# A change to a kernel

A Trainium2 kernel in Tile. Each change is traced through the code before it is run; then its result is given, and at the end why.

## The inputs

From the reference program:

~~~python
D_MODEL = 1024
BATCH = 1
SEQ = 256
DEPTH = 2
HGRN_WIDTH = D_MODEL // 2
HGRN_HEAD_DIM = 128
HGRN_HEADS = HGRN_WIDTH // HGRN_HEAD_DIM
HGRN_CHUNK = 64
HGRN_PROJ = 4 * HGRN_WIDTH
RWKV_WIDTH = D_MODEL // 2
RWKV_HEAD_DIM = 64
RWKV_HEADS = RWKV_WIDTH // RWKV_HEAD_DIM
RWKV_DECAY_LORA = 64
RWKV_AAA_LORA = 64
RWKV_GATE_LORA = 128
RWKV_LN_EPS = 64e-5
RWKV_PROJ = 3 * RWKV_WIDTH + RWKV_DECAY_LORA + RWKV_AAA_LORA + RWKV_GATE_LORA
AR_PROJ = HGRN_PROJ + RWKV_PROJ
ATTN_HEADS = 8
ATTN_HEAD_DIM = D_MODEL // ATTN_HEADS
MOBA_BLOCK = 256
MOBA_TOPK = 3
MOBA_QCHUNK = 64
ROPE_THETA = 10000.0
D_FF = 4 * D_MODEL
PLE_DIM = 256
N_EVEN = (DEPTH + 1) // 2
N_ODD = DEPTH // 2
NORM_EPS = 1e-6
DEPTH_2 = 1
CHUNK = 64
D_MIX = D_MODEL
C_CONV = D_MIX // 4
CONV_WIDTH = 31
N_HEADS = 8
HEAD_DIM = 64
D_ATT = N_HEADS * HEAD_DIM
D_Q_LAT = 256
D_KV_LAT = 128
IDX_HEADS = 8
IDX_DIM = 64
TOPK_MAX = 256
Q_BLOCK = 128
C_POOL = D_MIX // 4
POOL_WINDOWS = (2, 4, 8, 16)
N_GROUPS = 4
def setup_inputs(seed=0):
    out = dict(first_inputs(seed))
    for name, value in second_inputs(seed + 1).items():
        if name != "x":
            out[name + "_2"] = value
    return out
def setup_inputs(seed=0):
    import zlib
    import numpy as np
    out = dict(_drawn_inputs(seed))
    spreads = {}
    factors = {'hgrn_lb': 3.672,
     'hgrn_onorm': 2.802,
     'rwkv_w2': 8.0,
     'rwkv_a2': 3.958,
     'rwkv_kk': 8.0,
     'rwkv_ka': 2.883,
     'rwkv_ln_w': 3.048,
     'rwkv_ln_b': 6.899,
     'q_norm': 8.0,
     'k_norm': 8.0,
     'norm1_g_2': 8.0,
     'conv_b_2': 8.0,
     'conv_ln_g_2': 8.0,
     'conv_ln_b_2': 8.0,
     'q_norm_g_2': 8.0,
     'kv_norm_g_2': 8.0,
     'w_uq_2': 3.973,
     'w_uk_2': 3.839,
     'pool_scale_2': 7.923,
     'norm2_g_2': 6.173,
     'router_g_b_2': 8.0,
     'router_e_b_2': 8.0}
    for name, (base, spread) in spreads.items():
        noise = np.random.default_rng([zlib.crc32(name.encode()), seed]).standard_normal(out[name].shape)
        drawn = base * np.exp(spread * noise) if base else spread * noise
        out[name] = jnp.asarray(drawn.astype(out[name].dtype))
    for name, factor in factors.items():
        out[name] = (out[name] * factor).astype(out[name].dtype)
    return out
~~~

## The kernel

This version passes the check below. Parts that the changes do not touch are left out, as marked.

~~~python
from contextlib import ExitStack, nullcontext
import numpy as np
import concourse.bass as bass
import concourse.tile as tile
from concourse import mybir
from concourse._compat import with_exitstack
F32 = mybir.dt.float32
F32R = mybir.dt.float32r
U8 = mybir.dt.uint8
BF16 = mybir.dt.bfloat16
I32 = mybir.dt.int32
AF = mybir.ActivationFunctionType
ALU = mybir.AluOpType
AX = mybir.AxisListType
PSUM = bass.MemoryType.PSUM
S = 256
D = 1024
KT = 8
EPS = 1e-6
BIG = -1e30
# ... lines 21 to 27 stand in the diff
COLS = {}
def _layout_cols():
    o = 0
    for name, n in (("attn_norm0", 8), ("attn_norm1", 8), ("mlp_norm0", 8), ("mlp_norm1", 8), ("mu", 14),
                    ("w0", 4), ("a0", 4), ("k_k", 4), ("k_a", 4), ("r_k", 4), ("lb", 12), ("norm1_g", 8),
                    ("norm2_g", 8), ("cq_g", 2), ("conv_k", 62), ("conv_b", 2), ("conv_ln_g", 2),
                    ("conv_ln_b", 2), ("pool_scale", 2), ("c", 8), ("ln_w", 4), ("ln_b", 4), ("onorm", 4),
                    ("pidx", 1), ("cup", 7), ("clow", 2), ("mod_b", 48)):
        COLS[name] = (o, n)
        o += n
# ... lines 38 to 40 left out
def tile_body(ctx, tc, a, out, stop=None, dbg=None):
    nc = tc.nc
    V, A, G, T = nc.vector, nc.scalar, nc.gpsimd, nc.tensor
    mult, add, sub, amax = ALU.mult, ALU.add, ALU.subtract, ALU.max
    const = ctx.enter_context(tc.tile_pool(name="const", bufs=1))
    keep = ctx.enter_context(tc.tile_pool(name="keep", bufs=1))
    wpool = []
    wsp = []
    mp = []
    last = [None]
    w0 = ctx.enter_context(tc.tile_pool(name="w0", bufs=1))
    pa = ctx.enter_context(tc.tile_pool(name="pa", bufs=4, space=PSUM))
    ppool = []
    def psa():
        return pa.tile([128, 512], F32, name="acc")
# ... lines 56 to 60 left out
        if dbg is not None and name in dbg:
# ... lines 62 to 64 left out
    x = keep.tile([128, 2, D], F32, name="x")
    for tb in range(2):
        nc.sync.dma_start(x[:, tb, :], a["x"][tb * 128:(tb + 1) * 128, :])
    tshift = w0.tile([128, 8, 128], F32, name="tshift", tag="aTh", padded_shape=[128, 16, 128])
# ... lines 69 to 71 left out
    ident = const.tile([128, 128], F32, name="ident")
    V.tensor_scalar(ident, tshift[:, 0, :], cols[:, COLS["pidx"][0]:COLS["pidx"][0] + 1], None, op0=ALU.is_equal)
    ones = const.tile([128, 1], F32, name="ones")
    G.memset(ones, 1.0)
    mhalf = const.tile([128, 16], F32, name="mhalf")
    G.memset(mhalf, -0.5)
    def col(name, i=0, n=1):
        o, _ = COLS[name]
        return cols[:, o + i:o + i + n]
    def row_bcast(pool, name, src, n, eng=None):
        t = pool.tile([128, n], F32, name=name)
        (eng or nc.scalar).dma_start(t, src.partition_broadcast(128))
        return t
    def slab(src, k, n):
        t = wpool[-1].tile([128, k, n], F32, name="w", tag="w", padded_shape=[128, 2048 // n, n])
        last[0] = nc.sync.dma_start(t, src.rearrange("(k p) n -> p k n", p=128))
        return t
    def split_tile(src, k, n, eng=None):
        t = wsp[-1].tile([128, 2, k, n], F32R, name="s", tag="s", padded_shape=[128, 2, 1024 // n, n])
        hi, lo = t[:, 0], t[:, 1]
        A.copy(hi, src)
        (eng or V).tensor_tensor(lo, src, hi, sub)
        return hi, lo
    def split_rows(src, k, n, eng=None):
# ... lines 96 to 98 left out
        for k0 in range(0, k, kk):
            hi, lo = split_tile(t[:, k0:k0 + kk, :], kk, n, eng)
            res += [(hi[:, i, :], lo[:, i, :]) for i in range(kk)]
        return res
    def split_cols(src, n, eng=None):
        t = slab(src, KT, n)
        return [split_tile(t[:, :, c:c + 128], KT, 128, eng) for c in range(0, n, 128)]
    def mm3(p, lhs, rhs, start, stop):
        T.matmul(p, lhs[0], rhs[0], start=start, stop=False)
        T.matmul(p, lhs[1], rhs[0], start=False, stop=False)
        T.matmul(p, lhs[0], rhs[1], start=False, stop=stop)
    def split(dst, i, src, scale=None, bias=None):
        if scale is None:
            A.copy(dst[0], src)
            V.tensor_tensor(dst[1], src, dst[0], sub)
        else:
            A.activation(dst[0], src, AF.Copy, scale=scale)
            V.scalar_tensor_tensor(dst[1], src, scale, dst[0], op0=mult, op1=sub)
    def pair(name):
        return (w0.tile([128, KT, S], F32R, name=name + "h"), w0.tile([128, KT, S], F32R, name=name + "l"))
    def rsqrt_small(outap, inap, scale, eps):
        n = inap.shape[-1]
        G.tensor_scalar(outap, inap, scale, eps, op0=mult, op1=add)
        G.tensor_tensor(outap, outap, mhalf[:, :n], ALU.pow)
    def token_rstd(name):
        ss = w0.tile([128, 2, 2], F32, name="ss", bufs=2)
        rs = keep.tile([128, 2], F32, name=name)
        def part(h):
            for tb in range(2):
                junk = w0.tile([128, 512], BF16, name="junk", bufs=2)
                A.activation(junk, x[:, tb, h * 512:(h + 1) * 512], AF.Square, accum_out=ss[:, h, tb:tb + 1])
        def finish():
            G.tensor_tensor(ss[:, 0], ss[:, 0], ss[:, 1], add)
            rsqrt_small(rs, ss[:, 0], 1.0 / D, EPS)
            return rs, ss[:, 0]
        return part, finish
    def full_rstd(name):
        part, finish = token_rstd(name)
        part(0)
        part(1)
        return finish()
    def transpose_tokens(src, dst, kts, evac):
        for k0 in range(0, len(kts), 2):
            p = psb()
            for i, kt in enumerate(kts[k0:k0 + 2]):
                for tb in range(2):
                    T.transpose(p[:, i * 256 + tb * 128:i * 256 + tb * 128 + 128], src(tb, kt), ident)
            for i, kt in enumerate(kts[k0:k0 + 2]):
# ... lines 147 to 149 left out
    def scaled(i, dst, src, s):
        if i % 2:
            A.activation(dst, src, AF.Copy, scale=s)
        else:
            V.tensor_scalar(dst, src, s, None, op0=mult)
    def plain(i, dst, src):
        if i % 2:
            A.copy(dst, src)
        else:
            V.tensor_copy(dst, src)
# ... lines 160 to 169 left out
    def mm_feat(p, w, act, nk, col0, m=128):
        for k in range(nk):
            T.matmul(p, w[:, k, col0:col0 + m], act[:, k, :], start=(k == 0), stop=(k == nk - 1))
    def mm_feat3(p, w, act, nk):
        for k in range(nk):
            mm3(p, (w[0][:, k, :], w[1][:, k, :]), (act[0][:, k, :], act[1][:, k, :]), k == 0, k == nk - 1)
    def dense_tok(act, nkt, src, ncol, consume, steps=None, mid=None):
        ak = act if callable(act) else lambda i, k, t: act[i][:, k, t]
        for h in range(ncol // 512):
            acc = [psa(), psa()]
            for k0 in range(0, nkt, 4):
                w = split_rows(src[k0 * 128:(k0 + 4) * 128, h * 512:(h + 1) * 512], 4, 512)
                for k in range(k0, k0 + 4):
                    for tb in range(2):
                        ts = slice(tb * 128, tb * 128 + 128)
                        mm3(acc[tb], (ak(0, k, ts), ak(1, k, ts)), w[k - k0], k == 0, k == nkt - 1)
# ... lines 186 to 189 left out
            for tb in range(2):
                consume(tb, h, acc[tb])
    def residual(tb, h, p):
        xs = x[:, tb, h * 512:(h + 1) * 512]
        V.tensor_tensor(xs, xs, p, add)
    def out2(yT, consume, mid):
        acc = [[psa() for tb in range(2)] for h in range(2)]
        def rows(w, h, ks, tbs=range(2)):
            for tb in tbs:
                ts = slice(tb * 128, tb * 128 + 128)
                for k in ks:
                    mm3(acc[h][tb], (yT[0][:, KORD[k], ts], yT[1][:, KORD[k], ts]), w[k % 4], k == 0, k == KT - 1)
# ... lines 202 to 206 left out
        for h in range(2):
            for tb in range(2):
                rows(w[h], h, (6, 7), [tb])
                consume(tb, h, acc[h][tb])
# ... lines 211 to 213 left out
    A.activation(cond, col("c", 0, 8), AF.Tanh, scale=0.5)
    V.scalar_tensor_tensor(cond, cond, 1.0, col("c", 0, 8), op0=add, op1=mult)
    V.tensor_scalar(cond, cond, 0.5, None, op0=mult)
    mc = keep.tile([128, 3, 4, 4], F32, name="mc")
    mcf = mc.rearrange("p g (s h) i -> p (g s) (h i)", s=2)
    def modulation():
        for g in range(3):
            acc = mp[-1].tile([128, 2048], F32, name="macc")
            for k in range(KT):
                w = wm.tile([128, 2048], F32, name="wm", tag="w")
                with tc.issue_after(last[0].ins):
                    nc.sync.dma_start(w, a["mod_w"][k * 128:(k + 1) * 128, g * 2048:(g + 1) * 2048])
                for q in range(4):
                    ac, wq = acc[:, q * 512:(q + 1) * 512], w[:, q * 512:(q + 1) * 512]
# ... lines 228 to 234 left out
            for q in range(4):
                T.matmul(p[32 * q:32 * q + 32, :], ones.to_broadcast([128, 32]), acc[:, q * 512:(q + 1) * 512],
                         start=True, stop=True)
            t = mp[-1].tile([128, 512], F32, name="mrow")
            A.copy(t, p)
            p = psf()
            for i in range(4):
                T.transpose(p[:, i * 128:(i + 1) * 128], t[:, i * 128:(i + 1) * 128], ident)
# ... lines 243 to 245 left out
    def mixer0():
        es = ctx.enter_context(ExitStack())
        R = es.enter_context(tc.tile_pool(name="R0", bufs=1))
        RW = es.enter_context(tc.tile_pool(name="R0w", bufs=2))
# ... lines 250 to 258 left out
        def t2(shape, name):
            return RW.tile(shape, F32, name=name, tag="t2", bufs=5)
        rs, _ = full_rstd("rs0")
        xn = [r4([128, D], f"xn{tb}") for tb in range(2)]
        for tb in range(2):
            V.tensor_scalar(xn[tb], x[:, tb, :], rs[:, tb:tb + 1], None, op0=mult)
# ... lines 265 to 295 left out
        V.tensor_scalar(hw0, col("w0", 0, 8), 0.5, None, op0=mult)
# ... lines 297 to 310 left out
        def tick(n=1):
            for _ in range(n):
                while fills and next(fills[0], fills) is fills:
                    fills.pop(0)
        def proj(c0, use, eng=(None, None), steps=0):
            t = slab(a["w_in_ar"][:, c0:c0 + 256], KT, 256)
            for i in range(2):
                w = split_tile(t[:, :, i * 128:(i + 1) * 128], KT, 128, eng[i])
                p = psa()[:, 0:256]
                mm_feat3(p, w, hT, KT)
                use(i, p)
                tick(steps)
        def shifted(dst, p, t):
            e = RW.tile([128, S + 1], F32, name="ext")
            G.memset(e[:, 0:1], 0.0)
            A.activation(e[:, 1:S + 1], p, AF.Copy, scale=col("mu", t))
# ... lines 327 to 330 left out
        proj(3584, lambda i, p: shifted((wa, gd)[i], p, i))
        A.activation(wa[0:64, :], wa[0:64, :], AF.Tanh)
        A.activation(gd, gd, AF.Tanh, scale=0.5)
        V.tensor_scalar(gd, gd, 0.5, 0.5, op0=mult, op1=add)
# ... lines 335 to 362 left out
        A.activation(Lc, Lc, AF.Exp, scale=-1.0)
# ... lines 364 to 384 left out
        V.tensor_scalar(ta, ta, 0.5, 0.5, op0=mult, op1=add)
# ... lines 386 to 461 left out
        def pairs():
            for b in range(2):
# ... lines 464 to 474 left out
                for j in range(4):
# ... lines 476 to 484 left out
                    for h in range(2):
                        hs = slice(j * 128 + h * 64, j * 128 + h * 64 + 64)
# ... lines 487 to 503 left out
        def levels():
            def first(l, b, hh):
# ... lines 506 to 512 left out
            def then(l, o, Wm):
                hs = slice(o, o + 4)
# ... lines 515 to 523 left out
            last = None
            for l in range(4, 7):
                for b in range(2):
                    for hh in range(2):
# ... lines 528 to 530 left out
                        last = g
# ... lines 532 to 537 left out
        def chain():
            SAs = [t2([128, 512], f"SA{b}") for b in range(2)]
            def inner(b):
                ps = psb()
                for h in range(8):
                    hs = slice(h * 64, h * 64 + 64)
# ... lines 544 to 553 left out
            for h in range(2):
                hs = slice(h * 64, h * 64 + 64)
# ... lines 556 to 565 left out
            for b in range(2):
                py = psb()
                for j in range(4):
# ... lines 569 to 571 left out
                    for h in range(2 * j, 2 * j + 2):
                        hs = slice(h * 64, h * 64 + 64)
# ... lines 574 to 606 left out
        A.activation(hE, hE, AF.Exp, scale=-1.0)
        A.activation(n1, hE, AF.Ln, bias=1.0)
# ... lines 609 to 681 left out
        for b in range(2):
            p = psa()
            for h in range(4):
                hs = slice(h * 128, h * 128 + 128)
# ... lines 686 to 714 left out
    def ffn(l, every, xf, mid):
        es = ExitStack()
        mp.append(es.enter_context(tc.tile_pool(name="mp", bufs=1, reuse_waits="tile")))
        xT, half, finish = xf
        half(1)
        rs, _ = finish()
        rs2 = keep.tile([128, 2], F32, name=f"rsf2{l}")
        G.tensor_tensor(rs2, rs, rs, mult)
        acc = [[psa() for h in range(2)] for tb in range(2)]
# ... lines 724 to 739 left out
        def down(j):
            if j % 2 == 0:
                for i, w in enumerate(split_rows(a["w_down"][l][j * 128:(j + 2) * 128, :], 2, 1024)):
                    wd[j + i] = w
            w, (uh, ul) = wd.pop(j), us.pop(j)
            for tb in range(2):
                ts = slice(tb * 128, tb * 128 + 128)
                for h in range(2):
                    hs = slice(h * 512, h * 512 + 512)
                    mm3(acc[tb][h], (uh[:, ts], ul[:, ts]), (w[0][:, hs], w[1][:, hs]), j == 0, j == 31)
        def finish_half(h):
            w = split_rows(a["w_down"][l][28 * 128:32 * 128, h * 512:(h + 1) * 512], 4, 512)
            for j in range(28, 32):
                uh, ul = us[j]
                for tb in range(2):
                    ts = slice(tb * 128, tb * 128 + 128)
                    mm3(acc[tb][h], (uh[:, ts], ul[:, ts]), w[j - 28], False, j == 31)
                if h and j == 29:
                    mid()
            for tb in range(2):
                xs = x[:, tb, h * 512:(h + 1) * 512]
                V.scalar_tensor_tensor(xs, acc[tb][h], rs2[:, tb:tb + 1], xs, op0=mult, op1=add)
# ... lines 762 to 776 left out
    def ple_rows(l):
        pT = work.tile([128, 2, S], F32, name="pT")
        nc.sync.dma_start(pT, a["pT"][l].rearrange("(k p) t -> p k t", p=128))
        w = slab(a["ple_proj"][l], 2, D)
        gr = work.tile([128, D], F32, name="rowb", bufs=1)
        nc.sync.dma_start(gr, a["ple_norm"][l].partition_broadcast(128))
        pg = work.tile([128, 2, D], F32, name="pg", bufs=1)
        ss = work.tile([128, 2, 2], F32, name="pss")
        rh = keep.tile([128, 2], F32, name=f"rh{l}")
        for tb in range(2):
            for h in range(2):
# ... lines 788 to 791 left out
                junk = work.tile([128, 512], BF16, name="junk2")
                A.activation(junk, p, AF.Square, accum_out=ss[:, tb, h:h + 1])
                V.tensor_tensor(pg[:, tb, h * 512:(h + 1) * 512], p, gr[:, h * 512:(h + 1) * 512], mult)
        G.tensor_tensor(rh, ss[:, :, 0], ss[:, :, 1], add)
        rsqrt_small(rh, rh, 1.0 / D, EPS)
        G.tensor_scalar(rh, rh, 0.5, None, op0=mult)
        return pg, rh
    def ple(l, rows, xf, mid):
        pg, rh = rows
        xT, half, _ = xf
        half(1)
        def gate(tb, h, p):
            th = work.tile([128, 512], F32, name="th")
            A.activation(th, p, AF.Tanh, scale=0.5)
            V.scalar_tensor_tensor(th, th, 1.0, pg[:, tb, h * 512:(h + 1) * 512], op0=add, op1=mult)
            xs = x[:, tb, h * 512:(h + 1) * 512]
            V.scalar_tensor_tensor(xs, th, rh[:, tb:tb + 1], xs, op0=mult, op1=add)
        dense_tok(xT, KT, a["ple_gate"][l], D, gate, mid=mid)
    def attention(oT, xf):
        es = ctx.enter_context(ExitStack())
        R = es.enter_context(tc.tile_pool(name="R1", bufs=1, reuse_waits="tile"))
        RW = es.enter_context(tc.tile_pool(name="R1w", bufs=3, reuse_waits="tile"))
# ... lines 814 to 827 left out
        xT, half, finish = xf
        half(1)
        rs, ss = finish()
        epsx = R.tile([128, 2], F32, name="epsx")
        G.tensor_scalar(epsx, ss, EPS / D, EPS * EPS, op0=mult, op1=add)
        v = R.tile([128, 2, D], F32, name="v")
        qk = {}
        rr = R.tile([128, 2, 2, 8], F32, name="rr")
        def usev(tb, h, p):
            A.activation(v[:, tb, h * 512:(h + 1) * 512], p, AF.Copy, scale=rs[:, tb:tb + 1])
        def useqk(m, half):
            def use(tb, _, p):
                r = rr[:, m, tb, 4 * half:4 * half + 4]
                for h in range(4):
                    junk = RW.tile([128, 128], BF16, name="junk")
                    A.activation(junk, p[:, h * 128:(h + 1) * 128], AF.Square, accum_out=r[:, h:h + 1])
                G.tensor_scalar(r, r, 1.0 / 128, epsx[:, tb:tb + 1], op0=mult, op1=add)
                G.tensor_tensor(r, r, mhalf[:, 0:4], ALU.pow)
                d = qk[m, tb, half] = R.tile([128, 512], F32, name="qk", bufs=8)
                t = RW.tile([128, 512], F32, name="sq", bufs=2)
# ... lines 848 to 861 left out
        def turned(h):
            p = psb()
            for m in range(2):
                for tb in range(2):
                    T.transpose(p[:, m * 256 + tb * 128:m * 256 + tb * 128 + 128],
                                qk[m, tb, h // 4][:, h % 4 * 128:h % 4 * 128 + 128], ident)
            t = RW.tile([128, 512], F32, name="qkT")
            A.copy(t, p)
            state[h] = t
        def probs(h):
# ... lines 872 to 876 left out
            e = state[h] = RW.tile([128, 384], F32, name="e", bufs=4)
            st = RW.tile([128, 12], F32, name="ast", bufs=4)
# ... lines 879 to 885 left out
            A.activation(e[:, 0:128], e[:, 0:128], AF.Exp, scale=r[:, 0:1], bias=st[:, 4:5], accum_out=st[:, 6:7])
            A.activation(e[:, 128:256], e[:, 128:256], AF.Exp, scale=r[:, 1:2], bias=st[:, 5:6], accum_out=st[:, 7:8])
            A.activation(e[:, 256:384], p[:, 256:384], AF.Exp, scale=r[:, 1:2], bias=st[:, 5:6], accum_out=st[:, 8:9])
# ... lines 889 to 892 left out
        def probs_turned(h):
            e = state[h]
            p = psb()
            for i, o in enumerate((0, 2, 1)):
                T.transpose(p[:, i * 128:(i + 1) * 128], e[:, o * 128:(o + 1) * 128], ident)
            eT = state[h] = RW.tile([128, 384], F32, name="eT", bufs=8)
            A.copy(eT, p[:, 0:384])
        def values(h):
            hs, eT = slice(h * 128, h * 128 + 128), state[h]
            p = psb()
            T.matmul(p[:, 0:256], v[:, 0, hs], eT[:, 0:256], start=True, stop=True)
            T.matmul(p[:, 128:256], v[:, 1, hs], eT[:, 256:384], start=False, stop=True, skip_group_check=True)
# ... lines 905 to 927 left out
        dense_tok(xT, KT, a["w_qkv"][:, 2048:3072], D, usev, steps=at_steps(plan))
        return es, at_steps({i: [(values, 4 + i)] for i in range(4)})
    def mod_gate(t, c, halves=(0, 1)):
        for h in halves:
            p = psf()
            for i in range(4):
                T.matmul(p[:, i * 128:(i + 1) * 128], mcf[:, c, 4 * h + i:4 * h + i + 1].to_broadcast([128, 128]),
                         ident, start=True, stop=True)
            A.copy(t[:, h * 512:(h + 1) * 512], p)
    def second(R, mcf, yT, rsx, consts):
        es = ctx.enter_context(ExitStack())
        R2 = es.enter_context(tc.tile_pool(name="R2", bufs=1))
        RW = es.enter_context(tc.tile_pool(name="R2w", bufs=2))
        def t2(shape, name):
            return R2.tile(shape, F32, name=name, tag="t2", bufs=9)
        def tcv(name):
            return R2.tile([128, 2, S], F32, name=name, tag="cv", bufs=2)
        gs = R2.tile([128, 8], F32, name="gs")
        V.scalar_tensor_tensor(gs, mcf[:, 1, :], 1.0, col("norm1_g", 0, 8), op0=add, op1=mult)
        smallw = R2.tile([128, 2304], F32, name="smallw")
# ... lines 948 to 951 left out
        c2 = R2.tile([128, 128 + 512], F32, name="c2")
        nc.sync.dma_start(c2, a["c2"])
        dmask, pinv = c2[:, 0:128], c2[:, 128:640].rearrange("p (i t) -> p i t", i=2)
        kvg = row_bcast(R2, "kvg", a["kv_g"], 128, nc.sync)
        rsx[0](1)
        rs, _ = rsx[1]()
        xn = {}
        for h in range(2):
            for tb in range(2):
                t = xn[tb, h] = t2([128, 2, S], "xn").rearrange("p a b -> p (a b)")
                V.tensor_scalar(t, x[:, tb, h * 512:(h + 1) * 512], rs[:, tb:tb + 1], None, op0=mult)
        hT = pair("xT")
        def ev(kt, p):
            t = RW.tile([128, S], F32, name="hf")
            V.tensor_scalar(t, p, gs[:, kt:kt + 1], mcf[:, 0, kt:kt + 1], op0=mult, op1=add)
            A.copy(hT[0][:, kt, :], t)
            (G if kt % 2 else V).tensor_tensor(hT[1][:, kt, :], t, hT[0][:, kt, :], sub)
        transpose_tokens(lambda tb, kt: xn[tb, kt // 4][:, kt % 4 * 128:(kt % 4 + 1) * 128], None, list(range(KT)), ev)
        def proj(c0, use, eng=None):
            w = split_cols(a["w_z"][:, c0:c0 + 256], 256, eng)
            for i in range(2):
                p = psa()[:, 0:256]
                mm_feat3(p, w[i], hT, KT)
                use(i, p)
        u = R2.tile([128, 2, 30 + S], F32, name="u")
        G.memset(u[:, :, 0:30], 0.0)
        av = tcv("av")
        proj(1024, lambda i, p: A.copy(av[:, i, :], p))
        def useg(i, p):
            th = RW.tile([128, S], F32, name="cgt")
            A.activation(th, p, AF.Tanh, scale=0.5)
            V.scalar_tensor_tensor(u[:, i, 30:], th, 1.0, av[:, i, :], op0=add, op1=mult)
        proj(1280, useg)
        ck = R2.tile([128, S], F32, name="ck")
# ... lines 986 to 988 left out
        wf8 = R2.tile([128, S], F32, name="wf8")
        def use0(i, p):
            if i == 0:
                A.copy(ck, p)
            else:
                V.tensor_copy(kib[0:64, 0, :], p[0:64, :])
                A.copy(kib[64:128, 1, :], p[0:64, :])
                V.tensor_scalar(wf8[64:72, :], p[64:72, :], 512.0 ** -0.5, None, op0=mult)
        proj(0, use0)
        p = psb()
        for tb in range(2):
            T.transpose(p[:, tb * 8:tb * 8 + 8], wf8[64:72, tb * 128:(tb + 1) * 128], ident[64:72, 64:72])
        wit = R2.tile([128, 2, 8], F32, name="wit")
        V.tensor_copy(wit, p[:, 0:16].rearrange("p (b h) -> p b h", b=2))
        moe_prepare(consts, RW.tile([128, 768], F32, name="rt", tag="de", bufs=3))
        p = psb()
        for tb in range(2):
            T.transpose(p[:, tb * 128:(tb + 1) * 128], ck[:, tb * 128:(tb + 1) * 128], ident)
        ks = R2.tile([128, 4], F32, name="ks")
        for tb in range(2):
            junk = RW.tile([128, 128], BF16, name="kj")
            A.activation(junk, p[:, tb * 128:(tb + 1) * 128], AF.Square, accum_out=ks[:, tb:tb + 1])
        rsqrt_small(ks[:, 2:4], ks[:, 0:2], 1.0 / 128, EPS)
        kn = R2.tile([128, 2, 128], F32, name="kn")
        for tb in range(2):
            V.scalar_tensor_tensor(kn[:, tb, :], p[:, tb * 128:(tb + 1) * 128], ks[:, 2 + tb:3 + tb], kvg, op0=mult, op1=mult)
        p = psb()
        for tb in range(2):
            T.transpose(p[:, tb * 128:(tb + 1) * 128], kn[:, tb, :], ident)
        ckT = R2.tile([128, S], F32, name="ckT")
        A.copy(ckT, p[:, 0:256])
        kbd = []
        for j in range(4):
# ... lines 1022 to 1027 left out
            A.copy(t[0:64, 0, :], p[0:64, 0:256])
            A.copy(t[64:128, 1, :], p[64:128, 0:256])
        vv = R2.tile([128, 2, 512], F32, name="vv")
        for b in range(2):
            p = psb()
            T.matmul(p, ckT[:, b * 128:(b + 1) * 128], w_uv, start=True, stop=True)
            A.copy(vv[:, b, :], p)
        qi = R2.tile([128, 4, S], F32, name="qi")
        sel = [R2.tile([128, 128 * (b + 1)], F32, name=f"sc{b}") for b in range(2)]
        for j2 in range(2):
            proj(256 + 256 * j2, lambda i, p: A.copy(qi[:, 2 * j2 + i, :], p))
            for j in (2 * j2, 2 * j2 + 1):
                for b in range(2):
                    nk, sc = 128 * (b + 1), sel[b]
                    p = psb()
                    p2 = p[:, 0:2 * nk].rearrange("p (h k) -> p h k", h=2)
                    T.matmul(p2, qi[:, j, b * 128:(b + 1) * 128], kib[:, :, 0:nk], start=True, stop=True)
                    rel = RW.tile([128, 2, 256], F32, name="rel", tag="de", padded_shape=[128, 2, 384], bufs=3)
                    A.activation(rel[:, :, 0:nk], p2, AF.Relu)
# ... lines 1047 to 1055 stand in the diff
            for r in range(8):
                m8 = RW.tile([128, 8], F32, name="m8")
# ... lines 1058 to 1068 stand in the diff
            A.activation(csq[:, i, :], p, AF.Square)
            A.activation(cg[:, i, :], p, AF.Copy, scale=col("cq_g", i))
        proj(768, usecq)
        rq = R2.tile([128, 2], F32, name="rq")
        p = psb()
        for tb in range(2):
            for i in range(2):
                T.matmul(p[:, tb:tb + 1], csq[:, i, tb * 128:(tb + 1) * 128], ones[:, 0:1], start=(i == 0), stop=(i == 1))
        A.copy(rq, p[:, 0:2])
        rsqrt_small(rq, rq, 1.0 / 256, EPS)
        G.tensor_scalar(rq, rq, 0.125, None, op0=mult)
        qT = R2.tile([128, 4, S], F32, name="qT")
        for j in range(4):
# ... lines 1082 to 1087 stand in the diff
                nk = 128 * (b + 1)
                o = 0 if b == 0 else 128
                p = psa()
                p2 = p[:, 0:2 * nk].rearrange("p (h k) -> p h k", h=2)
                T.matmul(p2, qT[:, j, b * 128:(b + 1) * 128], kbd[j][:, :, 0:nk], start=True, stop=True)
                st = RW.tile([128, 8], F32, name="dst", bufs=4)
                eb = e[:, :, o:o + nk]
                for i in range(2):
                    V.tensor_tensor_reduce(eb[:, i, :], p2[:, i, :], sel[b], 1.0, -3e38, add, amax, st[:, i:i + 1])
                V.tensor_scalar(st[:, 2:4], st[:, 0:2], rq[:, b:b + 1], -1.0, op0=mult, op1=mult)
                for i in range(2):
                    A.activation(eb[:, i, :], eb[:, i, :], AF.Exp, scale=rq[:, b:b + 1], bias=st[:, 2 + i:3 + i],
                                 accum_out=st[:, 4 + i:5 + i])
                V.reciprocal(st[:, 6:8], st[:, 4:6])
                if b == 0:
                    for i in range(2):
                        A.activation(eb[:, i, :], eb[:, i, :], AF.Copy, scale=st[:, 6 + i:7 + i])
                else:
                    V.tensor_tensor(eb, eb, st[:, 6:8, None].to_broadcast([128, 2, nk]), mult)
            return e
        def context(j, e):
            po = psb()
            for i in range(2):
                p = psb()
                for n, o in enumerate((0, 1, 2)):
                    T.transpose(p[:, n * 128:(n + 1) * 128], e[:, i, o * 128:(o + 1) * 128], ident)
                eT = RW.tile([128, 384], F32, name="deT")
                plain(i, eT, p[:, 0:384])
                h = 2 * j + i
                ps = po[i * 64:(i + 1) * 64, :]
                T.matmul(ps[:, 0:256], vv[:, 0, h * 64:(h + 1) * 64], eT[:, 0:256], start=True, stop=True)
                after = T.matmul(ps[:, 128:256], vv[:, 1, h * 64:(h + 1) * 64], eT[:, 256:384], start=False, stop=True,
                                 skip_group_check=True)
            split((yT[0][:, 2 + j, :], yT[1][:, 2 + j, :]), j, po[:, 0:256])
            return after
        gate1 = R.tile([128, D], F32, name="gate1")
        mod_gate(gate1, 2)
        pm = s2[:, :, 16:]
        def pool_mean():
            G.memset(s2[:, :, 0:16], 0.0)
            G.memset(s4[:, :, 0:16], 0.0)
            G.tensor_tensor(s2[:, :, 1:], pe[:, :, 1:], pe[:, :, 0:15 + S], add)
            G.tensor_tensor(s4[:, :, 2:], s2[:, :, 2:], s2[:, :, 0:14 + S], add)
            G.tensor_tensor(s2[:, 1, 4:], s4[:, 1, 4:], s4[:, 1, 0:12 + S], add)
            G.tensor_copy(s2[64:128, 0, :], s4[64:128, 0, :])
            G.tensor_copy(s4[64:128, 1, :], s2[64:128, 1, :])
            G.tensor_tensor(s2[64:128, 1, 8:], s4[64:128, 1, 8:], s4[64:128, 1, 0:8 + S], add)
            G.tensor_tensor(pm, pm, pinv, mult)
            G.tensor_tensor(pm, pm, pe[:, :, 16:], sub)
        def pooled():
            for i in range(2):
# ... lines 1139 to 1144 stand in the diff
        cv2 = tcv("cv2")[:, 0, :]
        for w in range(31):
            order = tc.issue_after(chosen.ins) if w >= W0 else nullcontext()
            with order:
                for i in range(2):
                    uw, kw = u[:, i, w:w + S], ckh[:, i, w:w + 1]
                    if w == 0:
                        V.tensor_scalar(cv[:, i, :], uw, kw, col("conv_b", i), op0=mult, op1=add)
                    elif i == 0 or w < NV:
                        V.scalar_tensor_tensor(cv[:, i, :], uw, kw, cv[:, i, :], op0=mult, op1=add)
                    elif w == NV:
                        A.activation(cv2, uw, AF.Copy, scale=kw)
                    else:
# ... lines 1158 to 1164 stand in the diff
        V.tensor_scalar(hln[:, 2:4], col("conv_ln_b", 0, 2), 0.5, None, op0=mult)
        p = psa()
        for tb in range(2):
            for i in range(2):
                T.transpose(p[:, tb * 256 + i * 128:tb * 256 + (i + 1) * 128], cv[:, i, tb * 128:(tb + 1) * 128], ident)
        ct = tcv("ct")
        bs_ = R2.tile([128, 2, 6], F32, name="bns")
        mv = R2.tile([128, 2, 4], F32, name="mv")
        for tb in range(2):
            V.bn_stats(bs_[:, tb, :], p[:, tb * 256:(tb + 1) * 256])
            V.bn_aggr(mv[:, tb, 0:2], bs_[:, tb, :])
        G.tensor_scalar(mv[:, :, 2], mv[:, :, 1], 1.0, EPS, op0=mult, op1=add)
        G.tensor_tensor(mv[:, :, 2], mv[:, :, 2], mhalf[:, 0:2], ALU.pow)
        for tb in range(2):
            V.tensor_scalar(ct[:, tb, :], p[:, tb * 256:(tb + 1) * 256], mv[:, tb, 0:1], mv[:, tb, 2:3], op0=sub, op1=mult)
        p = psa()
        for i in range(2):
            for tb in range(2):
                T.transpose(p[:, i * 256 + tb * 128:i * 256 + (tb + 1) * 128], ct[:, tb, i * 128:(i + 1) * 128], ident)
        for i in range(2):
            yh = RW.tile([128, S], F32, name="yh", tag="hf")
            th = RW.tile([128, S], F32, name="cgt")
            V.tensor_scalar(yh, p[:, i * 256:(i + 1) * 256], hln[:, i:i + 1], hln[:, 2 + i:3 + i], op0=mult, op1=add)
# ... lines 1188 to 1202 stand in the diff
            V.tensor_tensor(t, p, gate1[:, hs], mult)
            V.tensor_tensor(x[:, tb, hs], x[:, tb, hs], t, add)
        return es, mixres
    def moe_constants(R):
        c3 = R.tile([128, 352], F32, name="c3")
        nc.sync.dma_start(c3, a["c3"])
        iota, tri, base32, gbase, run8, run4, thr = (
            c3[:, o:o + n] for o, n in ((0, 128), (128, 128), (256, 32), (288, 32), (320, 16), (336, 8), (344, 7)))
        rb = row_bcast(R, "rb", a["router_b"], 36, nc.sync)
# ... lines 1212 to 1230 left out
    def moe(consts, mcf, plg, rstd):
        es = ctx.enter_context(ExitStack())
        R3 = es.enter_context(tc.tile_pool(name="R3", bufs=1))
        RW = es.enter_context(tc.tile_pool(name="R3w", bufs=2))
        gs, iota, tri, base32, gbase, run8, run4, thr, rb, rw, rwg, trib, oneb = consts
        sh = mcf[:, 3, :]
        lg = R3.tile([128, 2, 36], F32, name="lg")
        rs, _ = rstd()
        for tb in range(2):
            V.scalar_tensor_tensor(lg[:, tb, :], plg[tb], rs[:, tb:tb + 1], rb, op0=mult, op1=add)
        dump("lg", lg)
        xn = R3.tile([128, 2, D], F32, name="xn3")
        for tb in range(2):
            A.activation(xn[:, tb, :], x[:, tb, :], AF.Copy, scale=rs[:, tb:tb + 1])
        def affine(i, dst, p, kt):
            if i % 2:
                A.activation(dst, p, AF.Identity, scale=gs[:, kt:kt + 1], bias=sh[:, kt:kt + 1])
            else:
                V.tensor_scalar(dst, p, gs[:, kt:kt + 1], sh[:, kt:kt + 1], op0=mult, op1=add)
        gate2 = RM.tile([128, D], F32, name="gate2")
        mod_gate(gate2, 5, [0])
        s1 = R3.tile([128, 2, 8], F32, name="s1")
        t4 = R3.tile([128, 2, 4], F32, name="t4")
        go = R3.tile([128, 2, 4], F32, name="go")
        el = R3.tile([128, 2, 8], F32, name="el")
        t32 = R3.tile([128, 2, 32], F32, name="t32")
        oh = [R3.tile([128, 2, 8], F32, name=f"oh{k}") for k in range(2)]
        cs = R3.tile([128, 16], F32, name="cs")
        OH = R3.tile([128, 2, 2, 32], F32, name="OH")
        M = R3.tile([128, 2, 32], BF16, name="M")
# ... lines 1261 to 1272 left out
        V.scalar_tensor_tensor(el, oh[0], BIG, el, op0=mult, op1=add)
# ... lines 1274 to 1282 left out
        with tc.issue_after(ranked.ins):
            mod_gate(gate2, 5, [1])
        over = R3.tile([128, 2, 2, 32], F32, name="over")
        slot = R3.tile([128, 2, 2], F32, name="slot")
        slot4 = slot.rearrange("p b k -> p (b k)")
        bsel = R3.tile([128, 2, 2], F32, name="bsel")
# ... lines 1289 to 1295 left out
        over2 = R3.tile([128, 2, 2, 32], F32, name="over2")
        rsel = R3.tile([128, 4], F32, name="rsel")
        past = R3.tile([128, 4, 7], F32, name="past")
        fl = R3.tile([128, 4], F32, name="fl")
# ... lines 1300 to 1304 left out
        V.scalar_tensor_tensor(slot4, fl, 992.0, rsel, op0=mult, op1=add)
        dump("slot", slot)
        sg = R3.tile([128, 8, 4], F32, name="sg")
        V.tensor_tensor(sg, slot4[:, None, :].to_broadcast([128, 8, 4]), gbase.rearrange("p (g c) -> p g c", g=8), sub)
        V.scalar_tensor_tensor(s1[:, :, 5:6], s1[:, :, 4:5], 1.0, s1[:, :, 1:2], op0=add, op1=mult)
        gt = R3.tile([128, 2, 2], F32, name="gt3")
# ... lines 1311 to 1313 left out
        more = R3.tile([128, 4], F32, name="more")
        cmax = R3.tile([128, 9], F32, name="cmax")
        cint = R3.tile([128, 1], I32, name="cint")
        def count_rounds():
# ... lines 1318 to 1321 left out
            V.tensor_tensor(cmax[:, 1:8], cmax[:, 0:1].to_broadcast([128, 7]), thr, ALU.is_gt)
            V.tensor_reduce(cmax[:, 8:9], cmax[:, 1:8], AX.X, add)
            V.tensor_copy(cint, cmax[:, 8:9])
            V.tensor_scalar(more, slot4, -1024.0, None, op0=add)
        slots = ([(wm, "w")] * 2 + [(w0, "xTl")] + [(we, "w")] * 4 + [(wpool[-1], "w")] * 3 + [(wsp[-1], "s")] * 4
                 + [(w0, "aTh"), (w0, "aTl"), (w0, "xTh")])
        turn = [0]
        def expert(src):
            pool, tag = slots[turn[0] % len(slots)]
            turn[0] += 1
# ... lines 1332 to 1338 stand in the diff
            for tb in range(2):
                c0, c1 = sl[:, 2 * tb:2 * tb + 1], sl[:, 2 * tb + 1:2 * tb + 2]
                V.tensor_scalar(oo[:, tb, :], iota, c0, None, op0=ALU.is_equal)
                V.scalar_tensor_tensor(oo[:, tb, :], iota, c1, oo[:, tb, :], op0=ALU.is_equal, op1=add)
                V.tensor_scalar(og[:, tb, :], iota, c0, gt[:, tb, 0:1], op0=ALU.is_equal, op1=mult)
                V.tensor_scalar(o2[:, tb, :], iota, c1, gt[:, tb, 1:2], op0=ALU.is_equal, op1=mult)
                V.tensor_tensor(og[:, tb, :], og[:, tb, :], o2[:, tb, :], add)
            xg = RW.tile([128, 8, 128], F32, name="xg")
            for k0 in range(0, 8, 4):
# ... lines 1348 to 1355 left out
            for w in (w1, w3):
# ... lines 1357 to 1363 left out
            th = RW.tile([128, 512], F32, name="mth")
            A.activation(th, hp[0], AF.Tanh, scale=0.5)
# ... lines 1366 to 1368 left out
            for i in range(4):
                T.transpose(p[:, i * 128:(i + 1) * 128], th[:, i * 128:(i + 1) * 128], ident)
            ht = RW.tile([128, 4, 128], F32, name="ht")
            A.copy(ht, p.rearrange("p (i s) -> p i s", i=4))
            p = psb()
            for tb in range(2):
                T.transpose(p[:, tb * 128:(tb + 1) * 128], og[:, tb, :], ident)
            ogT = RW.tile([128, 256], F32, name="ogT", bufs=1)
            A.copy(ogT, p[:, 0:256])
            for h in range(2):
                p = psb()
                for i in range(4):
                    t = expert(w2[:, i * 128:(i + 1) * 128, h * 512:(h + 1) * 512])
                    for e in range(4):
# ... lines 1383 to 1420 stand in the diff
    ppool[:] = [ctx.enter_context(tc.tile_pool(name="pb", bufs=3, space=PSUM)),
                ctx.enter_context(tc.tile_pool(name="pf", bufs=1, space=PSUM))]
    aT, e0 = mixer0()
    e0.close()
    RM = ctx.enter_context(tc.tile_pool(name="RM", bufs=1, reuse_waits="tile"))
    wm = ctx.enter_context(tc.tile_pool(name="wm", bufs=2, reuse_waits="tile"))
    part = modulation()
    xf = x_to_features("xT", col("mlp_norm0", 0, 8), "rsf0")
    dense_tok(aT, KT, a["w_out_ar"], D, residual, mid=lambda: xf[1](0))
# ... lines 1430 to 1432 left out
    work = e1.enter_context(tc.tile_pool(name="work1", bufs=2, reuse_waits="tile"))
    rows = ffn(0, 2, xf, lambda: xp[1](0))
# ... lines 1435 to 1442 left out
    dense_tok(oT, KT, a["w_o"], D, residual, steps=hook, mid=lambda: xg[1](0))
    es.close()
    e1 = ctx.enter_context(ExitStack())
    work = e1.enter_context(tc.tile_pool(name="work2", bufs=2, reuse_waits="tile"))
# ... lines 1447 to 1457 left out
    xT = w0.tile([128, KT, S], F32, name="xT3", tag="xTh")
    plg = []
    def half(h):
        transpose_tokens(lambda tb, kt: x[:, tb, kt * 128:(kt + 1) * 128], xT, list(range(4 * h, 4 * h + 4)),
                         lambda kt, p: plain(kt, xT[:, kt, :], p))
# ... lines 1463 to 1474 left out
def host(inputs):
# ... lines 1476 to 1480 left out
    parts = {
# ... lines 1482 to 1484 left out
        "w0": fcol(g["rwkv_w0"][0]), "a0": fcol(g["rwkv_a0"][0]), "k_k": fcol(g["rwkv_kk"][0]),
# ... lines 1486 to 1521 left out
    d["w_z"] = np.concatenate([w[:, 768:896], ki, w[:, 1472:1480], np.zeros((D, 56), f), w[:, 896:1408], w[:, 512:768], w[:, 0:512], w[:, 1480:1736]], 1)
    pw = np.zeros((128, 2, 128), f)
    for n in range(4):
        r = slice(64 * (n % 2), 64 * (n % 2) + 64)
# ... lines 1526 to 1534 left out
    d["w_out2"] = g["w_out_2"][0].reshape(KT, 128, D)[KORD].reshape(D, D)
    d["router_w"] = np.concatenate([g["router_g_w_2"][0], g["router_e_w_2"][0].reshape(D, 32)], 1)
# ... lines 1537 to 1542 left out
    d["exp_w1"], d["exp_w3"], d["exp_w2"] = g["exp_w1_2"][0], g["exp_w3_2"][0], g["exp_w2_2"][0]
    d["final_g"] = g["final_g_2"]
    return d
def kernel(**inputs):
# ... lines 1547 to 1556 left out
    out = nc.dram_tensor("out_0_dram", (S, D), F32, kind="ExternalOutput").ap()
# ... lines 1558 to 1560 left out
    return r.results[0]["out_0_dram"].reshape(1, S, D)
~~~

## The check

Each version is built for the chip and then run in the instruction-level simulator with its race detector on. The run must end, and the outputs must be finite and agree with the reference within bounds. A version can fail by a data race, a semaphore race, a deadlock, NaN or inf, wrong values, a read of memory that it has not written, or a refusal by the build. The simulator fills memory that was never written with NaN and refuses most reads of bytes that still belong to an earlier tile. Tile gives a tile its slot at its first write; tiles of one tag take their slots in the order in which the code first writes them, while other ready work may be reordered; a deadlock over slots is found when the kernel is built. The race detector takes semaphore waits and drains, with what follows from them, as order. Queue order serves between TensorE's matmuls and transposes, except in the row-tile case below; on another engine it does not order a compute instruction's write after an earlier compute instruction's read, whatever the distance. It also counts as data races, when nothing orders them, two engines on one PSUM bank and 32-partition quadrant, reads included; two matmuls from different row tiles of one tiling mode into one bank and quadrant; and two Pool instructions in which different Q7 cores both read or both write the same 16 partitions, the cores being counted from each operand's start partition. A wait on an engine's compute instruction covers its earlier compute instructions. Most reads of SBUF or PSUM bytes last written under another tensor's name are refused, padding included.

## Change 1, to the kernel above

~~~diff
--- before.py
+++ after.py
@@ -21,7 +21,7 @@
 DECAY = 0.6065306597126334
 NV = 8
 W0 = 31
-KORD = [0, 1, 6, 7, 2, 3, 4, 5]
+KORD = [6, 7, 2, 3, 4, 5, 0, 1]
 PLACE = dict(al=0, bd00=1, bd01=2, bd10=3, bd11=4, rh=5, rx=6, vx=7, vt=8, bkt=9, Ekr0=10, Ekr1=11, Ebr0=12, Ebr1=13,
              bon=14, gt=15, hE=16, n1=17, bc=18, hq=1, hv=2, hg=3, xn0=10, xn1=11, lora=12, Lc=13, eL=14, kp=15, yy0=12, yy1=13, oo=1,
              z2=4, z3=17, ST=6, STx=7)
@@ -1047,9 +1047,9 @@
                     for i in range(2):
                         w = wit[:, b, 2 * j + i:2 * j + i + 1]
                         if j + i == 0:
-                            summed = V.tensor_scalar(sc, rel[:, i, 0:nk], w, None, op0=mult)
+                            V.tensor_scalar(sc, rel[:, i, 0:nk], w, None, op0=mult)
                         else:
-                            summed = V.scalar_tensor_tensor(sc, rel[:, i, 0:nk], w, sc, op0=mult, op1=add)
+                            V.scalar_tensor_tensor(sc, rel[:, i, 0:nk], w, sc, op0=mult, op1=add)
         for b in range(2):
             sc = sel[b]
             V.tensor_tensor(sc[:, 128 * b:], sc[:, 128 * b:], dmask, add)
@@ -1058,11 +1058,6 @@
                 V.max(m8, sc)
                 V.match_replace(sc, m8, sc, -3e38)
             chosen = V.tensor_scalar(sc, sc, -2e38, BIG, op0=ALU.is_gt, op1=mult)
-        pe = R2.tile([128, 2, 16 + S], F32, name="pe")
-        s2 = R2.tile([128, 2, 16 + S], F32, name="s2")
-        s4 = R2.tile([128, 2, 16 + S], F32, name="s4")
-        G.memset(pe[:, :, 0:16], 0.0)
-        proj(1536, lambda i, p: A.copy(pe[:, i, 16:], p))
         cg = t2([128, 2, S], "cg")
         csq = t2([128, 2, S], "csq")
         def usecq(i, p):
@@ -1082,6 +1077,11 @@
             p = psb()[:, 0:256]
             mm_feat(p, w_uq, cg, 2, j * 128)
             A.copy(qT[:, j, :], p)
+        pe = R2.tile([128, 2, 16 + S], F32, name="pe")
+        s2 = R2.tile([128, 2, 16 + S], F32, name="s2")
+        s4 = R2.tile([128, 2, 16 + S], F32, name="s4")
+        G.memset(pe[:, :, 0:16], 0.0)
+        proj(1536, lambda i, p: A.copy(pe[:, i, 16:], p), G)
         def soft(j):
             e = RW.tile([128, 2, 384], F32, name="de", bufs=3)
             for b in range(2):
@@ -1139,6 +1139,16 @@
                 p = psa()
                 T.matmul(p[:, 0:256], pool_w[:, i, :], pm[:, i, :], start=True, stop=True)
                 split((yT[0][:, 6 + i, :], yT[1][:, 6 + i, :]), i, p[:, 0:256], col("pool_scale", i))
+        e = soft(0)
+        for j in range(4):
+            e2 = soft(j + 1) if j < 3 else None
+            after = context(j, e)
+            e = e2
+            if j == 0:
+                pool_mean()
+            if j == 1:
+                with tc.issue_after(after.ins):
+                    pooled()
         ckh = R2.tile([128, 2, 31], F32, name="ckh")
         V.tensor_scalar(ckh, col("conv_k", 0, 62).rearrange("p (i w) -> p i w", i=2), 0.5, None, op0=mult)
         cv = tcv("cv")
@@ -1158,7 +1168,7 @@
                         t = RW.tile([128, S], F32, name="tap", tag="hf")
                         A.activation(t, uw, AF.Copy, scale=kw)
                         G.tensor_tensor(cv2, cv2, t, add)
-        with tc.issue_after(summed.ins):
+        with tc.issue_after(chosen.ins):
             V.tensor_tensor(cv[:, 1, :], cv[:, 1, :], cv2, add)
         hln = R2.tile([128, 4], F32, name="hln")
         V.tensor_scalar(hln[:, 0:2], col("conv_ln_g", 0, 2), 0.5, None, op0=mult)
@@ -1188,15 +1198,6 @@
             A.activation(th, yh, AF.Tanh)
             V.scalar_tensor_tensor(yh, th, 1.0, yh, op0=add, op1=mult)
             split((yT[0][:, i, :], yT[1][:, i, :]), i, yh)
-        pool_mean()
-        e = soft(0)
-        for j in range(4):
-            e2 = soft(j + 1) if j < 3 else None
-            after = context(j, e)
-            e = e2
-            if j == 1:
-                with tc.issue_after(after.ins):
-                    pooled()
         def mixres(tb, h, p):
             t = RW.tile([128, 512], F32, name="mix", tag="de", padded_shape=[128, 768], bufs=3)
             hs = slice(h * 512, h * 512 + 512)
@@ -1332,7 +1333,7 @@
             t = pool.tile([128, 4, 512], F32, name="ew", tag=tag)
             nc.sync.dma_start(t, src.rearrange("e p n -> p e n"))
             return t
-        def group(sl, w1, w3, w2, acc, first, last):
+        def group(sl, w1, w3, w2, acc, first, last, done=None):
             oo = RW.tile([128, 2, 128], F32, name="oo")
             og = RW.tile([128, 2, 128], F32, name="og")
             o2 = RW.tile([128, 2, 128], F32, name="o2", bufs=1)
@@ -1383,38 +1384,61 @@
                         T.matmul(p[32 * e:32 * e + 32, :], ht[:, i, 32 * e:32 * e + 32], t[:, e, :],
                                  start=(i == 0), stop=(i == 3))
                 y = RW.tile([128, 512], F32, name="y3")
-                A.copy(y, p)
+                V.tensor_tensor(y, p, gate2[:, h * 512:(h + 1) * 512], mult)
                 for tb in range(2):
                     T.matmul(acc[tb][h], ogT[:, tb * 128:(tb + 1) * 128], y, start=first, stop=last)
-        def add_moe(acc):
-            for h in range(2):
-                for tb in range(2):
-                    t = RW.tile([128, 512], F32, name="mth")
-                    hs = slice(h * 512, h * 512 + 512)
-                    V.tensor_tensor(t, acc[tb][h], gate2[:, hs], mult)
-                    V.tensor_tensor(x[:, tb, hs], x[:, tb, hs], t, add)
+                    if done:
+                        done(tb, h)
         fg = row_bcast(R3, "fg", a["final_g"], D)
         acc = [[psa() for h in range(2)] for tb in range(2)]
+        for tb in range(2):
+            for h in range(2):
+                T.matmul(acc[tb][h], ident, x[:, tb, h * 512:(h + 1) * 512], start=True, stop=False)
+        ss = R3.tile([128, 2, 2], F32, name="fss")
+        fr = R3.tile([128, 2], F32, name="frs")
+        xf = []
+        def done(tb, h):
+            if not xf:
+                xf[:] = [wsp[-1].tile([128, D], F32, name="xf", tag="s") for i in range(2)]
+            junk = w0.tile([128, 512], BF16, name="junk", bufs=2)
+            A.activation(junk, acc[tb][h], AF.Square, accum_out=ss[:, h, tb:tb + 1])
+            hs = slice(h * 512, h * 512 + 512)
+            V.tensor_tensor(xf[tb][:, hs], acc[tb][h], fg[:, hs], mult)
+            if h == 0 and tb:
+                V.tensor_scalar(ss[:, 0], ss[:, 0], 1.0 / D, EPS, op0=mult, op1=add)
+            if h:
+                V.scalar_tensor_tensor(fr[:, tb:tb + 1], ss[:, 1, tb:tb + 1], 1.0 / D, ss[:, 0, tb:tb + 1], op0=mult, op1=add)
+                G.tensor_tensor(fr[:, tb:tb + 1], fr[:, tb:tb + 1], mhalf[:, 0:1], ALU.pow)
+                V.tensor_scalar(xf[tb][:, 0:512], xf[tb][:, 0:512], fr[:, tb:tb + 1], None, op0=mult)
+                A.activation(xf[tb][:, 512:D], xf[tb][:, 512:D], AF.Copy, scale=fr[:, tb:tb + 1])
+                for i, eng in enumerate((nc.sync, nc.scalar)):
+                    hs = slice(i * 512, i * 512 + 512)
+                    eng.dma_start(out[tb * 128:(tb + 1) * 128, hs], xf[tb][:, hs])
         for g in range(8):
             es4 = slice(4 * g, 4 * g + 4)
-            group(sg[:, g, :], a["exp_w1"][es4], a["exp_w3"][es4], a["exp_w2"][es4], acc, g == 0, g == 7)
+            group(sg[:, g, :], a["exp_w1"][es4], a["exp_w3"][es4], a["exp_w2"][es4], acc, False, g == 7,
+                  done if g == 7 else None)
             if g == 0:
                 count_rounds()
-        add_moe(acc)
         rounds = nc.values_load(cint[0:1, 0:1], min_val=0, max_val=7)
         with tc.If(rounds > 0):
+            for tb in range(2):
+                for h in range(2):
+                    V.tensor_copy(x[:, tb, h * 512:(h + 1) * 512], acc[tb][h])
             with tc.For_i(0, rounds, 1):
                 with tc.For_i(0, 32, 4) as e0:
-                    acc = [[psa() for h in range(2)] for tb in range(2)]
+                    acc2 = [[psa() for h in range(2)] for tb in range(2)]
                     es4 = bass.ds(e0, 4)
-                    group(more, a["exp_w1"][es4], a["exp_w3"][es4], a["exp_w2"][es4], acc, True, True)
-                    add_moe(acc)
+                    group(more, a["exp_w1"][es4], a["exp_w3"][es4], a["exp_w2"][es4], acc2, True, True)
+                    for tb in range(2):
+                        for h in range(2):
+                            xs = x[:, tb, h * 512:(h + 1) * 512]
+                            V.tensor_tensor(xs, xs, acc2[tb][h], add)
                     V.tensor_scalar(more, more, -128.0, None, op0=add)
-        rs, _ = full_rstd("rs4")
-        for tb in range(2):
-            o = wsp[-1].tile([128, D], F32, name="o", tag="s")
-            V.scalar_tensor_tensor(o, x[:, tb, :], rs[:, tb:tb + 1], fg, op0=mult, op1=mult)
-            nc.sync.dma_start(out[tb * 128:(tb + 1) * 128, :], o)
+            rs, _ = full_rstd("rs4")
+            for tb in range(2):
+                V.scalar_tensor_tensor(xf[tb], x[:, tb, :], rs[:, tb:tb + 1], fg, op0=mult, op1=mult)
+                nc.sync.dma_start(out[tb * 128:(tb + 1) * 128, :], xf[tb])
         es.close()
     wpool.append(ctx.enter_context(tc.tile_pool(name="wp", bufs=3)))
     wsp.append(ctx.enter_context(tc.tile_pool(name="ws", bufs=4)))
~~~

### Trace

1. The hunks, in order.
- `KORD` becomes `[6, 7, 2, 3, 4, 5, 0, 1]`: row order of `w_out2` and the `yT` index in `out2`.
- The name `summed` is dropped.
- `pe`, `s2`, `s4`, the memset and `proj(1536)` move after `qT`; the split's subtraction goes to GpSimd.
- The `soft`/`context` loop moves before the convolution, with `pool_mean()` at j == 0; tags `de`, `deT`, `dst`, `hf`, `cv`.
- The add of `cv2` is ordered after `chosen`.
- `group` gains `done`; `y` becomes `p * gate2` on VectorE; `add_moe` goes.
- Four identity matmuls seed `acc` with `x`; new `ss`, `fr`, `xf` (tag `s`); `done` squares, scales and stores.
- The `If` block reads `acc`, allocates `acc2` from `pa`, and now holds the last norm and a second store.

2. Does `KORD` stay consistent? The host builds `reshape(KT, 128, D)[KORD]` and `rows` reads `yT[0][:, KORD[k], ts]`. For k = 0 both are block 6, for k = 4 block 4, for k = 7 block 1. All eight blocks keep a writer: `context` 2 to 5, `pooled` 6 and 7, the convolution 0 and 1. Only the order of summation moves.

3. Is the GpSimd split legal? `tensor_tensor(lo, src, hi, sub)` has `src` in the `w` slab and `hi`, `lo` in tag `s`, all SBUF from partition 0 on 128 partitions, so each Q7 core reads and writes its own 16 partitions. `hi` is written by `A.copy(hi, src)` just before. Whether GpSimd may write float32r, the Trainium skill does not say; the passing line `(G if kt % 2 else V).tensor_tensor(hT[1][:, kt, :], ...)` has this very dtype mix, so the risk is small but left open.

4. The moved loop. `soft` needs `qT`, `rq`, `sel` and `kbd`, all written earlier. Tag `de` has 3 slots: j = 0 holds e0 and e1; j = 1 writes e2 while e1 is live, and e0 was last read in `context(0)`; j = 3 allocates none. `pool_mean` reads `pe[:, :, 0:16]` from the memset and `pe[:, i, 16:]` from the moved `proj`, both above it. `pooled` at j == 1 reads `pm` from j == 0. Tag `cv` has 2 slots and the order `av`, `cv`, `cv2`, `ct` is unchanged; `ct` gets the slot of `cv2` or `cv` after their last reads. `summed` has no printed use left. With `W0 = 31` the other `issue_after` is never taken. No cycle shows here.

5. The gate. Before: x + gate2 * sum(ogT.T @ y). After: x + sum(ogT.T @ (y * gate2)). `mod_gate` broadcasts one value per column to all 128 partitions, so the factor commutes with the matmul. The VectorE op has one PSUM input, `p`, and `gate2` is written in both halves by the two `mod_gate(gate2, 5, ...)` calls above.

6. The seed. Each `acc[tb][h]` is 512 fp32, 2 KiB, one whole bank. By the Trainium skill, "PSUM — Partial Sum Buffer", a first matmul clears the written-bits of its bank and overwrites, and later ones add. The seed has `start=True` on all 128 partitions and 512 columns; g = 0 to 6 have `start=False, stop=False`; g = 7 has `stop=True`. No other group shares these banks. The values hold.

7. `done`, run by hand in the order (tb, h) = (0,0), (1,0), (0,1), (1,1). The first two write `ss[:, 0, 0]` and `ss[:, 0, 1]`; at (1,0) both become s/1024 + EPS. At (0,1), `fr[:, 0] = ss[:, 1, 0]/1024 + ss[:, 0, 0]`, then the power -0.5; (1,1) does the same for column 1. Both halves of `xf[tb]` are written before the scaling. ScalarE's Square and VectorE's multiply both read one bank, which the same skill page counts as a collision when they overlap. Both name the same tile `acc[tb][h]`, and Tile serializes two engines on one bank within a tensor.

8. Slots of tag `s`, `bufs=4`. The `slots` list has 2 + 1 + 4 + 3 + 4 + 3 = 17 entries, four of them `s`. `xf` is 4096 bytes per partition against 8192 for `ew`, so the slot does not grow. `xf[0]` and `xf[1]` now live until the stores inside the `If`, which leaves 2 slots for `ew` tiles. The lines that load w1 and w3 are left out. In the w2 loop each `ew` tile is read by four matmuls directly after its load and then freed, so 2 slots turn over there.

9. Slots of `pa`, `bufs=4`, one tag from `name="acc"`. PSUM has 8 banks: `pa` 4, `pb` 3, `pf` 1. The four `acc` tiles fill `pa` from the seed on. Before the change their last read was `add_moe(acc)`, ahead of the `If`, so all four were free when the loop asked for four more. Now the last read is `V.tensor_copy(x[...], acc[tb][h])` inside the `If`, and `acc2` asks for four slots in two nested `For_i` loops inside that same `If`.

10. Can `acc2` get a slot? The first write of `acc2[0][0]` is the matmul into `acc[tb][h]` in the inner `group`, and it needs the release of an `acc` tile. The four tiles are created and first written outside the `If`. The copies are conditional: with `rounds == 0` they never run. Tile schedules an `If` as one unit that is not interleaved with outside instructions, and a tile's release depends on all its accessors. For a tile of the outer scope the accessor is therefore the whole block, and the release falls after the block ends. The block cannot end until `acc2` is written: 4 slots held, 4 wanted, 0 free. The build schedules the body whatever `rounds` is at run time. The placing of the release is an inference, since a release inside the block, after the copies, would break the cycle; the Trainium skill does not say.

11. If step 10 did not bite. In the `If`, `x` gets the old `x` plus the gated sum, each trip adds the gated `acc2`, and `more` steps by -128 as before. The second store overwrites rows of `out` that `done` wrote from two queues. These stores are ordered only by a completion wait; here the write of `xf[tb]` in the `If` must wait for both earlier DMAs that read it, and the second store follows that write, which orders them. With `rounds == 0` the `done` stores are the result.

12. Forecast. The slot cycle of step 10 does not depend on schedule or data and would be met at the build, before any run. It ranks first, though it rests on an inferred release point. The shortage on tag `s` in step 8 would give the same kind of failure and is less likely. Should the release sit inside the block, the version should pass, its riskiest access being the two-engine read of `acc[tb][h]` in `done`, closed by both lines naming one tile. The expected result is a deadlock over the `acc` slots found at the build.

Verdict before the run: it deadlocks (chance of passing: 40 in 100).

### Result

The version deadlocked.

~~~text
DeadlockException: Deadlock detected!
Tile ew_10627 (needed by I-10528, BassTileLoopBlock from kernel.py::1428) is waiting for a slot of tag 's' of pool 'ws' (bufs=4); only 2 of that tag's slots are held (by xf_10452, xf_10453), but this control-flow block can't start until as many are free as its body uses.
If the tiles on a line above must be live at the same time, raise bufs= for their tag or give some of them another tag.
  line 1582, in kernel: with _tile.TileContext(nc) as tc:
~~~

## Trying a fix

The message names the outer `For_i` inside the `If` (line 1428): its `ew` tiles need tag `s` of `ws`, `bufs=4`, while `xf_10452` and `xf_10453` hold 2. Step 8 saw those two lives but expected `ew` tiles to turn over in the remaining 2 slots. Instead, as the message puts it, this control-flow block can't start until as many slots of tag `s` are free as its body uses. The turn through the 17 `slots` entries likely reaches all four `s`. The change makes `done` allocate `xf` before the `If` and write it again after the loop, so the block waits for tiles whose last use follows it. The repair here ends `xf` at `done`'s stores: a new `o` after the loop, as before the change, needs no extra space or larger `bufs`.

~~~diff
--- before.py
+++ after.py
@@ -1438,6 +1438,7 @@
             rs, _ = full_rstd("rs4")
             for tb in range(2):
-                V.scalar_tensor_tensor(xf[tb], x[:, tb, :], rs[:, tb:tb + 1], fg, op0=mult, op1=mult)
-                nc.sync.dma_start(out[tb * 128:(tb + 1) * 128, :], xf[tb])
+                o = wsp[-1].tile([128, D], F32, name="o", tag="s")
+                V.scalar_tensor_tensor(o, x[:, tb, :], rs[:, tb:tb + 1], fg, op0=mult, op1=mult)
+                nc.sync.dma_start(out[tb * 128:(tb + 1) * 128, :], o)
         es.close()
     wpool.append(ctx.enter_context(tc.tile_pool(name="wp", bufs=3)))
~~~

Both `xf` tiles now end at stores outside the `If`, so four `s` slots can be free for the loop; `o` takes 2 after it. The main risk is hidden behind this message: four `acc` tiles may still hold `pa` against four `acc2`, if their release falls after the `If`. A smaller risk is the second store no longer waiting through `xf`; reuse of its slots by the loop likely orders it. Chance of passing: 70 in 100.

The patched version deadlocked.

~~~text
DeadlockException: Deadlock detected!
Tile acc_10552 (needed by I-10528, BassTileLoopBlock from kernel.py::1428) is waiting for a slot of tag 'acc' (without tag= or offset=, a tile's tag is its name) of pool 'pa' (bufs=4); all of that tag's slots are held by acc_8768, acc_8769, acc_8770, acc_8771.
If the tiles on a line above must be live at the same time, raise bufs= for their tag or give some of them another tag.
  line 1583, in kernel: with _tile.TileContext(nc) as tc:
~~~

### A second try, on top of the first

The first try cured the `s` shortage, which hid a second fault: no `xf` stands in the message now. The same outer `For_i` (line 1428) needs `acc_10552`, an `acc2` tile, since `psa` gives both names the tag `acc` in `pa`, `bufs=4`. `acc_8768` to `acc_8771` hold all 4. That is the cycle of steps 9 and 10: the four seeded tiles are created outside the `If`, but the change puts their last reads, the `V.tensor_copy` lines, inside it, so they still hold their slots when the loop asks for 4. The repair here ends their lives before the `If`. Moving the copies in front does that; PSUM has no spare bank, with 4 + 3 + 1 of 8 in use.

~~~diff
--- before.py
+++ after.py
@@ -1421,9 +1421,9 @@
             if g == 0:
                 count_rounds()
+        for tb in range(2):
+            for h in range(2):
+                V.tensor_copy(x[:, tb, h * 512:(h + 1) * 512], acc[tb][h])
         rounds = nc.values_load(cint[0:1, 0:1], min_val=0, max_val=7)
         with tc.If(rounds > 0):
-            for tb in range(2):
-                for h in range(2):
-                    V.tensor_copy(x[:, tb, h * 512:(h + 1) * 512], acc[tb][h])
             with tc.For_i(0, rounds, 1):
                 with tc.For_i(0, 32, 4) as e0:
~~~

With the copies ahead of the `If`, every read of the four `acc` tiles lies outside it, so 4 of 4 slots can be free for `acc2`, as in the passing version. With `rounds == 0` the copied `x` is not read again, so values hold. The copies share banks with the reads in `done`, which Tile orders on the same tile. What remains is a fault that both deadlocks hid, such as a race in `done` or the second store. Chance of passing: 80 in 100.

The patched version passed the check.

The pass confirms both cures together: the block can start, and `acc` is free for `acc2`. The run with the `o` edit alone showed that it did not suffice; the move of the copies alone was not run. That all four `s` slots are needed rests on left-out loads. The four copies now also run when `rounds` is 0, a condition given up. The value of `rounds` in the checked run is not printed, so the pass does not show that the body of the `If` ran, and the order of the second store after the stores in `done` stays argued from the reuse of the `s` slots. The patched version was not run on a chip.

## Why change 1 failed

Two rules decide, both from the messages and runs: a control-flow block whose body uses none of the tiles that hold a tag's slots starts only when as many slots of that tag are free as its body uses, and an outer tile last read inside an `If` still holds its slot at a loop in that `If`, even when the read stands before the loop. Before the change, `o` was created after the `If` and `add_moe(acc)` stood ahead of it.

On a chip. The build stops while the instructions are being ordered, so no program exists and nothing reaches a chip.

The trace in hindsight. Steps 9 and 10 hold: the `acc` shortage was real, and the run after the first patch reported it. It was not the first to be met.

Step 8 counted 17 entries and 2 slots left correctly, but "so 2 slots turn over there" does not carry over to the loop, which could not start with 2 free. Step 12 is wrong in calling the `s` shortage "less likely": it was reported first. Its "Should the release sit inside the block, the version should pass" is false too, since the shortage of `s` does not depend on where `acc` is released.

Step 3's float32r doubt is settled for build and simulator only, since the patched version keeps that line and passes.

To carry over. When a tile made before a `For_i` loop has its last use after the loop, or anywhere inside an `If` that was entered after the tile was made and holds the loop, count for that tile's tag the slots still held at the loop by tiles that the loop body does not use, and compare the remainder with the slots that the loop body uses. Turnover that suffices in unrolled code does not let the block start. After curing one tag, count the others.
